# A change to a kernel

A Trainium2 kernel in raw Bass. Each change is traced through the code before it is run; then its result is given, and at the end why.

## The inputs

From the reference program:

~~~python
D_MODEL = 2048
BATCH = 1
SEQ = 256
DEPTH = 1
MLA_HEADS = 8
MLA_Q_RANK = 768
MLA_KV_RANK = 512
MLA_NOPE = 128
MLA_ROPE = 64
MLA_V = 128
ROPE_THETA = 10000.0
Q_BLOCK = 128
NSA_HEADS = 8
NSA_GROUPS = 2
NSA_HPG = NSA_HEADS // NSA_GROUPS
NSA_DK = 192
NSA_DV = 128
CMP_LEN = 32
CMP_STRIDE = 16
CMP_HIDDEN = 256
SLC_LEN = 64
SLC_TOPN = 16
WINDOW = 512
N_BRANCH = 3
NSA_Q_BLOCK = 64
REL_BUCKETS = 32
REL_MAX_DIST = 128
D_FF = 5632
EPS = 1e-6
MIX_WIDTH = MLA_HEADS * MLA_V + NSA_HEADS * NSA_DV
IN_SPLITS = (
    MLA_Q_RANK,
    MLA_KV_RANK,
    MLA_ROPE,
    NSA_HEADS * NSA_DK,
    N_BRANCH * NSA_GROUPS * NSA_DK,
    N_BRANCH * NSA_GROUPS * NSA_DV,
    NSA_HEADS * N_BRANCH,
)
D_IN = sum(IN_SPLITS)
kernel_name = 'hybrid_mla_nsa_macaron_adaln'
_drawn_inputs = setup_inputs
def setup_inputs(seed: int = 0) -> dict:
    key = jax.random.key(seed)
    keys = iter(jax.random.split(key, 40))
    L, D = DEPTH, D_MODEL
    def nrm(shape, s=1.0):
        return jax.random.normal(next(keys), shape, jnp.float32) * s
    def w(shape, fan_in, s=1.0):
        return nrm(shape, s * fan_in ** -0.5)
    def gain(shape):
        return 1.0 + nrm(shape, 0.02)
    return {
        'x': nrm((BATCH, SEQ, D)),
        'c': nrm((BATCH, D)),
        'w_ada': w((L, D, 9 * D), D, 0.5),
        'b_ada': nrm((L, 9 * D), 0.02),
        'norm_ffn1': gain((L, D)),
        'w1_gate': w((L, D, D_FF), D),
        'w1_up': w((L, D, D_FF), D),
        'w1_down': w((L, D_FF, D), D_FF),
        'norm_mix': gain((L, D)),
        'w_in': w((L, D, D_IN), D),
        'mla_q_norm': gain((L, MLA_Q_RANK)),
        'w_uq': w((L, MLA_Q_RANK, MLA_HEADS * (MLA_NOPE + MLA_ROPE)), MLA_Q_RANK),
        'mla_kv_norm': gain((L, MLA_KV_RANK)),
        'w_ukv': w((L, MLA_KV_RANK, MLA_HEADS * (MLA_NOPE + MLA_V)), MLA_KV_RANK),
        'pe_cmp_k': nrm((L, CMP_LEN, NSA_DK), 0.1),
        'w_cmp_k1': w((L, CMP_LEN * NSA_DK, CMP_HIDDEN), CMP_LEN * NSA_DK),
        'w_cmp_k2': w((L, CMP_HIDDEN, NSA_DK), CMP_HIDDEN),
        'pe_cmp_v': nrm((L, CMP_LEN, NSA_DV), 0.1),
        'w_cmp_v1': w((L, CMP_LEN * NSA_DV, CMP_HIDDEN), CMP_LEN * NSA_DV),
        'w_cmp_v2': w((L, CMP_HIDDEN, NSA_DV), CMP_HIDDEN),
        'rel_bias': nrm((REL_BUCKETS, NSA_HEADS), 0.1),
        'w_out': w((L, MIX_WIDTH, D), MIX_WIDTH),
        'norm_ffn2': gain((L, D)),
        'w2_gate': w((L, D, D_FF), D),
        'w2_up': w((L, D, D_FF), D),
        'w2_down': w((L, D_FF, D), D_FF),
        'norm_final': gain((D,)),
    }
def setup_inputs(seed=0):
    import zlib
    import numpy as np
    out = dict(_drawn_inputs(seed))
    spreads = {}
    factors = {'b_ada': 3.779,
     'norm_ffn1': 8.0,
     'norm_mix': 8.0,
     'mla_q_norm': 8.0,
     'mla_kv_norm': 8.0,
     'pe_cmp_k': 8.0,
     'w_cmp_k1': 3.644,
     'w_cmp_k2': 3.633,
     'pe_cmp_v': 40.092,
     'rel_bias': 24.502,
     'norm_ffn2': 23.001,
     'norm_final': 8.504}
    for name, (base, spread) in spreads.items():
        noise = np.random.default_rng([zlib.crc32(name.encode()), seed]).standard_normal(out[name].shape)
        drawn = base * np.exp(spread * noise) if base else spread * noise
        out[name] = __import__('jax').numpy.asarray(drawn.astype(out[name].dtype))
    for name, factor in factors.items():
        out[name] = (out[name] * factor).astype(out[name].dtype)
    return out
~~~

## The kernel

This version passes the check below. Parts that the changes do not touch are left out, as marked.

~~~python
from contextlib import ExitStack
import numpy as np
import concourse.bass as bass
from concourse import mybir
P = 128
F32 = mybir.dt.float32
F32R = mybir.dt.float32r
ALU = mybir.AluOpType
ACT = mybir.ActivationFunctionType
AX = mybir.AxisListType
D, SEQ, FF = 2048, 256, 5632
TT = SEQ // P
KD = D // P
KF = FF // P
CW = 512
Q_RANK, KV_RANK, ROPE, NOPE, VD = 768, 512, 64, 128, 128
HEADS = 8
DK = NOPE + ROPE
GROUPS, HPG = 2, 4
CMP_LEN, CMP_STRIDE, CMP_HID = 32, 16, 256
N_CMP = (SEQ - CMP_LEN) // CMP_STRIDE + 1
BUCKETS, MAX_DIST = 32, 128
EPS = 1e-6
SCALE = float(DK) ** -0.5
MASKED = -1e30
CMP_IN_REACH = [min(N_CMP, ((t + 1) * P - CMP_LEN) // CMP_STRIDE + 1) for t in range(TT)]
C_Q, C_KV, C_KR = 0, Q_RANK, Q_RANK + KV_RANK
C_NQ = C_KR + ROPE
C_NK = C_NQ + HEADS * DK
C_NV = C_NK + 3 * GROUPS * DK
C_NG = C_NV + 3 * GROUPS * VD
D_IN = C_NG + HEADS * 3
LAST_W = D_IN - (D_IN // CW) * CW
RING = 4
ADA_CHUNKS = 9 * D // CW
START_CHUNKS = 8
START_STEPS = 9
HALF = KD // 2
HALVES = 2 * START_CHUNKS
CMP_PANELS = 24
# ... lines 41 to 50 stand in the diff
def slot_of(stage, j, last):
    if stage in ("uq", "ukv"):
        return min(range(RING), key=lambda s: last[s])
    panels = STAGES[stage][1]
    whole = panels // RING * RING
    if panels == whole:
        return j % RING
    return j % RING if j < whole - RING else (j - whole + RING) % (RING - 1)
def count_panels():
    table, uses, last, n = {}, [0] * RING, [None] * RING, 0
    for stage, (units, panels) in STAGES.items():
        for u in range(units):
            for j in range(panels):
                s = slot_of(stage, j, last)
                uses[s] += 1
                table[stage, u, j] = (n, uses[s], last[s], s)
                last[s] = n
                n += 1
    return table
def ada_column(q):
    return (1 - q % 2) * (START_CHUNKS // 2) + q // 2 if q < START_CHUNKS else q
def count_chunks():
    of = {("start", u): [(u, u % 2)] for u in range(START_CHUNKS)}
    where = ([("gu0", u, [0]) for u in range(1, STAGES["gu0"][0])] + [("dn0", u, [0, 1]) for u in range(4)]
             + [("win", u, [(u - 1) % 2]) for u in (1, 2, 3)]
             + [("late", 0, [1]), ("late", 1, [0]), ("late", 2, [1])]
             + [("gu1", u, [0]) for u in range(1, 5)])
    q = START_CHUNKS
    for stage, u, accs in where:
        of[stage, u] = [(q + e, a) for e, a in enumerate(accs)]
        q += len(accs)
    assert q == ADA_CHUNKS
    before, steps, uses, last, step = {}, {}, [0, 0], [None, None], 0
    for (stage, u), chunks in of.items():
        for q, a in chunks:
            if stage in ("start", "dn0", "win") or (stage, u) == ("late", 2):
                before[q] = (uses[a], last[a], None if last[a] is None else steps[last[a]] + 1)
            else:
                before[q] = (uses[a], q - 1, step - KD + 1)
            uses[a] += 1
            last[a] = q
            steps[q] = step
            step += START_STEPS if stage == "start" else KD
    steps[ADA_CHUNKS] = step
    return of, before, steps
# ... lines 96 to 98 left out
class Unit:
# ... lines 100 to 112 left out
    def slot(self, j):
# ... lines 114 to 145 left out
def rope_table():
    inv = np.float32(10000.0) ** (-np.arange(0, ROPE, 2, dtype=np.float32) / np.float32(ROPE))
    ang = np.arange(SEQ, dtype=np.float32)[:, None] * inv[None, :]
    both = np.stack([np.cos(ang), np.sin(ang)], 1).astype(np.float32)
    return np.ascontiguousarray(both.reshape(TT, P, 2, ROPE // 2).transpose(1, 0, 2, 3))
def decoder_layer(nc, x, c, w_ada, b_ada, norm_ffn1, w1_gate, w1_up, w1_down, norm_mix, w_in,
# ... lines 152 to 167 left out
    with ExitStack() as ctx:
# ... lines 169 to 190 left out
        with ExitStack() as s:
            rope_tmp = sb("rope_tmp", [P, 4, HEADS // 2 * ROPE // 2], within=s)
# ... lines 193 to 204 left out
        with ExitStack() as s:
# ... lines 206 to 213 left out
            rope_sb = sb("rope_sb", [P, TT, 2, ROPE // 2], within=s)
# ... lines 215 to 230 left out
        with ExitStack() as s:
            proj = sb("proj", [P, TT, D_IN], within=s)
            q_mla = sb("q_mla", [P, TT, HEADS * DK], within=s)
# ... lines 234 to 238 left out
            with ExitStack() as s2:
                kpe128 = sb("kpe128", [P, CMP_LEN, 32], within=s2)
                kpe64 = sb("kpe64", [ROPE, CMP_LEN, 32], within=s2)
                vpe = sb("vpe", [P, CMP_LEN, 32], within=s2)
            kv_mla = sb("kv_mla", [P, TT, HEADS * 2 * P], within=s)
            with ExitStack() as s2:
# ... lines 245 to 249 left out
                w2k = sb("w2k", [P, 2, DK], within=s2)
# ... lines 251 to 256 left out
        pe_sb = sb("pe_sb", [CMP_LEN, DK + VD])
# ... lines 258 to 263 left out
        cw_ring = q_mla[:, :, :].rearrange("p t n -> p (t n)")
# ... lines 265 to 268 left out
        T_BANK, ADA_BANK, MISC_BANK = 4, 6, 7
# ... lines 270 to 284 left out
        nrm = {n: {m: sem(f"{m}_{n}") for m in to_rstd + to_T} for n in ("ffn1", "mix", "ffn2", "mla")}
# ... lines 286 to 290 left out
        A = {n: sem(n) for n in ("bias_landed", "kr_turned", "kr_copied",
# ... lines 292 to 294 left out
                                 "kpe_done", "cw_used", "hid_done", "hid_turned", "hidT_copied",
# ... lines 296 to 302 left out
        NBANKS = {"ffn1": 1, "mix": 3, "ffn2": 2, "mla": 2, "o": 3}
# ... lines 304 to 312 left out
        cw_landed = [sem(f"cw_landed{s}") for s in range(CMP_RING)]
# ... lines 314 to 332 left out
        def _(sp):
            def load(U, j, src, width=CW):
                free = U.slot_free(j)
                if free is not None:
                    sp.wait_ge(lo_done, free)
                dst = raw[:, U.slot(j), :].rearrange("p (k n) -> p k n", k=2)[:, :, 0:width]
                sp.dma_start(dst, src).then_inc(raw_landed[U.slot(j)], 16)
            def columns(w, k, U, width=CW):
                return w[:, k:k + 2, bass.ds(U.column(), width)]
            def load_ada(U, e, p):
                col = U.at(lambda u: ada_column(ADA_OF[U.stage, u][e][0]))
                q0, a = ADA_OF[U.stage, U.first][e]
                if p == 0:
                    if ADA_BEFORE[q0][1] is not None:
                        sp.wait_ge(acc_step, U.at(lambda u: ADA_BEFORE[ADA_OF[U.stage, u][e][0]][2]))
                    else:
                        sp.wait_ge(rows_set, 1)
                    sp.dma_start(b_row[0:1, a, :], b_ada[0:1, bass.ds(col * CW, CW)]).then_inc(b_landed[a], 16)
                if U.stage == "gu0":
                    sp.wait_ge(acc_step, ada_steps(U, e, max(0, 2 * (p - RING + 1))))
                else:
                    sp.wait_ge(acc_step, ada_steps(U, e, 2 * (p - RING + 1)))
                sp.dma_start(ada_raw[:, p % RING, :].rearrange("p (k n) -> p k n", k=2),
                             w_ada_t[:, 2 * p:2 * p + 2, bass.ds(col * CW, CW)]).then_inc(ada_landed[p % RING], 16)
            def load_unit(U, panel):
                chunks = ADA_OF.get((U.stage, U.first), [])
                for j in range(STAGES[U.stage][1]):
                    p = j - ada_after.get(U.stage, 0)
                    if 0 <= p < 8 * len(chunks):
                        load_ada(U, p // 8, p % 8)
                    panel(U, j)
            def gate_up(f):
                def panel(U, j):
                    load(U, j, columns((gate_w, up_w)[j % 2][f], j // 2 * 2, U))
                return panel
            def rows_of(w, width=CW):
                return lambda U, j: load(U, j, columns(w, 2 * j, U, width), width)
            def load_half(i):
                q, a = i // 2, i // 2 % 2
                col = ada_column(q) * CW
                if i % 2 == 0:
                    if ADA_BEFORE[q][1] is not None:
                        sp.wait_ge(acc_step, ADA_BEFORE[q][2])
                    else:
                        sp.wait_ge(rows_set, 1)
                    sp.dma_start(b_row[0:1, a, :], b_ada[0:1, col:col + CW]).then_inc(b_landed[a], 16)
                if i >= RING:
                    sp.wait_ge(half_used, i - RING + 1)
                k = i % 2 * HALF
                sp.dma_start(ada_half[:, i % RING, :].rearrange("p (k n) -> p k n", k=HALF),
                             w_ada_t[:, k:k + HALF, col:col + CW]).then_inc(half_landed[i % RING], 16)
            for q in range(START_CHUNKS // 2):
                for i in range(4 * q, 4 * q + 4):
                    load_half(i)
                for j in range(4 * q, 4 * q + 4):
                    gate_up(0)(Unit("gu0", 0), j)
            for U in units(sp, "gu0", 1, STAGES["gu0"][0]):
                load_unit(U, gate_up(0))
            load_unit(Unit("dn0", 0), rows_of(down_w[0]))
            for U in units(sp, "dn0", 1, STAGES["dn0"][0]):
                load_unit(U, rows_of(down_w[0]))
            for p in range(CMP_FIRST):
                load_unit(Unit("win", p), rows_of(w_in_t))
            sp.wait_ge(mm_done, Unit("dn0", D // CW - 1).done(KF // 2 - 1))
            sp.dma_start(w2k[:, :, :], tiles(w_cmp_k2[0])).then_inc(A["cmp_w_landed"], 16)
# ... lines 398 to 418 stand in the diff
            sp.dma_start(bias[:, :, :], bass.AP(tensor=bias_scratch, offset=P - 1,
                                                ap=[[(HEADS + 1) * 384 - 1, P], [384, HEADS + 1], [1, SEQ]]))\
                .then_inc(A["bias_landed"], 16)
            for i, (U, j, w) in enumerate(small[RING:]):
                rows_of(w)(U, j)
                if i < 8:
                    load_ada(Unit("late", 0), 0, i)
            def out_rows(U, j):
                load(U, j, columns(w_out_t, 2 * j, U))
            for j in range(RING):
                out_rows(Unit("wout", 0), j)
            for e in (1, 2):
                for p in range(8):
                    load_ada(Unit("late", e), 0, p)
            for j in range(RING, STAGES["wout"][1]):
                out_rows(Unit("wout", 0), j)
            for U in units(sp, "wout", 1, STAGES["wout"][0]):
                load_unit(U, out_rows)
            load_unit(Unit("gu1", 0), gate_up(1))
            for a, b in ((1, 5), (5, STAGES["gu1"][0])):
                for U in units(sp, "gu1", a, b):
                    load_unit(U, gate_up(1))
            load_unit(Unit("dn1", 0), rows_of(down_w[1]))
            sp.wait_ge(gat[2]["gate_b_done"], 4)
            sp.dma_start(final_b[:, :], norm_final.rearrange("(a n) -> a n", a=1).broadcast_to([P, D]))\
                .then_inc(final_b_landed, 16)
            for U in units(sp, "dn1", 1, STAGES["dn1"][0]):
                load_unit(U, rows_of(down_w[1]))
            for i, (t, c) in enumerate(FINAL_PIECES):
                sp.wait_ge(final_done, i + 1)
                sl = slice(c * CW, (c + 1) * CW)
                sp.dma_start(out_t[:, t, sl], x_sb[:, t, sl]).then_inc(stored, 16)
            sp.wait_ge(stored, 16 * TT * (D // CW))
        @block.gpsimd
        def _(pool):
            pool.memset(b_row[:, :, :], 0.0).then_inc(rows_set, 1)
            pool.memset(silu_pad[:, :, :], 0.0).then_inc(silu_pad_set, 1)
            pool.memset(ones[:, :], 1.0).then_inc(ones_set, 1)
            pool.wait_ge(rel_landed, 16)
            pool.wait_ge(rel_set, 2)
            pool.tensor_copy(rel_rep[:, :, :], rel_sb[:, :].unsqueeze(2).broadcast_to([BUCKETS + 1, HEADS + 1, P]))\
                .then_inc(rel_rep_set, 1)
            n_step = 0
            def rotate(t1, t2, cos, sin, tmp):
# ... lines 463 to 479 left out
            pool.memset(kT64[ROPE:P], 0.0).then_inc(A["pads_set"], 1)
            pool.memset(kc64[ROPE:P], 0.0).then_inc(A["pads_set"], 1)
# ... lines 482 to 486 left out
            pool.memset(krT[0:ROPE], 0.0).then_inc(A["pads_set"], 1)
            pool.wait_ge(A["pads_set"], 3)
            for r in range(5):
                round_lo("mla", r, cqT if r < 3 else ckvT, 2 * r if r < 3 else 2 * r - 6)
            half, hh = ROPE // 2, HEADS // 2
            pool.wait_ge(A["rope_landed"], 16)
            pool.wait_ge(mod_done, LATE)
            for t in range(TT):
                kr = proj[:, t, C_KR:C_KR + ROPE]
                rotate(kr[:, 0:half], kr[:, half:ROPE], rope_sb[:, t, 0, :], rope_sb[:, t, 1, :],
                       [rope_tmp[:, o, 0:half] for o in range(4)])
            pool.wait_ge(copied["uq"], 2 * STAGES["uq"][0])
            for t in range(TT):
                for h0 in (0, hh):
                    qr = q_mla[:, t, h0 * DK:(h0 + hh) * DK].rearrange("p (h d) -> p h d", h=hh)
                    cos, sin = (rope_sb[:, t, o, :].unsqueeze(1).broadcast_to([P, hh, half]) for o in range(2))
                    rotate(qr[:, :, NOPE:NOPE + half], qr[:, :, NOPE + half:DK], cos, sin,
                           [rope_tmp[:, o, :].rearrange("p (h d) -> p h d", h=hh) for o in range(4)])
        @block.tensor
        def _(pe):
# ... lines 507 to 510 left out
            def panel(U, j, T, k, bank, first, last, width=CW, tile_ready=None):
                signal_tile = last and U.stage in TILE_BASE
                pe.wait_ge(lo_done, U.done(j))
                s = U.slot(j)
# ... lines 515 to 546 left out
            def turn_norm(n, r, src):
# ... lines 548 to 554 left out
                for kk in range(2):
                    for t in range(TT):
                        dst = ps[:, T_BANK + r % nb, (kk * TT + t) * P:(kk * TT + t + 1) * P]
                        mm = pe.transpose(dst, src(2 * r + kk, t), ident[:, :])
# ... lines 559 to 566 left out
            def rounds_ahead(n, r, src=x_tile):
                ahead = r + NBANKS[n] - 1
                if r >= 1 and ahead < KD // 2:
                    turn_norm(n, ahead, src)
# ... lines 571 to 663 left out
            def first_rounds(n, src, added=None):
                for r in range(NBANKS[n]):
                    if added is not None:
                        pe.wait_ge(added, 2 * (r // 2) + 2)
                    turn_norm(n, r, src)
# ... lines 669 to 691 left out
            def beside_win(p, j):
                if (p, j) == (3, 2):
                    pe.transpose(ps[:, MISC_BANK, 0:32], pe_sb[:, 0:P], id32)
                    pe.transpose(ps[0:ROPE, MISC_BANK, 32:64], pe_sb[:, P:DK], id32)
                    pe.transpose(ps[:, MISC_BANK, 64:96], pe_sb[:, DK:DK + VD], id32).then_inc(A["pe_turned"], 1)
# ... lines 697 to 704 left out
                if p >= CMP_FIRST:
                    for m in cmp_after((p - CMP_FIRST) * STAGES["win"][1] + j):
                        compress(m)
            def compress(m):
                which, l0, slot = m // 8, m % 8 * 4, m % CMP_RING
                if m == 0:
                    pe.wait_ge(A["cmp_pads_set"], 3)
                if m % 8 == 0:
                    pe.wait_ge(A["kpe_done"], (4, 8, 12)[which])
                pe.wait_ge(cw_landed[slot], 16 * (m // CMP_RING + 1))
                blocks, rows = ((kpe128, P), (kpe64, ROPE), (vpe, P))[which]
                for l in range(4):
                    mm = pe.matmul(ps[32 * l:32 * l + 32, V_BANK if which == 2 else K_BANK, 0:CMP_HID], blocks[:, l0 + l, :],
                                   cw_ring[0:rows, (slot * 4 + l) * CMP_HID:(slot * 4 + l + 1) * CMP_HID],
                                   start=m in (0, 16), stop=m in (15, 23))
                mm.then_inc(A["cw_used"], 1)
# ... lines 721 to 726 left out
                mm.then_inc(A["v_turned_c"], 1)
            def turn_keys(r):
                k0 = C_NK + 2 * r * DK
                pe.wait_ge(copied["win"], win_copied((k0, k0 + 2 * DK)))
                for i in range(2):
                    for t in range(TT):
                        k0 = C_NK + (2 * r + i) * DK
                        cols = slice(i * SEQ + t * P, i * SEQ + (t + 1) * P)
                        pe.transpose(ps[:, T_BANK, cols], proj[:, t, k0:k0 + P], ident[:, :])
                        mm = pe.transpose(ps[0:ROPE, T_BANK + 1, cols], proj[:, t, k0 + P:k0 + DK], ident[:, :])
                mm.then_inc(A["k_turned"], 1)
            pe.wait_ge(mod_done, ADA_OF["win", 1][0][0])
            first_rounds("mix", x_tile, res["dn0"]["x_added"])
            for p, u in enumerate(WIN_ORDER):
                project_in(Unit("win", p), LAST_W if u == STAGES["win"][0] - 1 else CW)
            def turn_mla(r):
                if r == 0:
                    pe.wait_ge(A["kT_copied"], 3)
                    pe.wait_ge(A["kT64_copied"], 3)
                    pe.wait_ge(nrm["mla"]["xn_done"], 4)
                c0 = C_Q if r < 3 else C_KV - 6 * P
                turn_norm("mla", r, lambda k, t: proj[:, t, c0 + k * P:c0 + (k + 1) * P])
            n = GROUPS * N_CMP
            def turn_hidden():
                pe.wait_ge(A["hid_done"], 2)
                pe.wait_ge(A["pick_set"], 1)
                for i in range(4):
                    mm = pe.matmul(ps[:, 2, i * 32:(i + 1) * 32], hid[:, i // 2, i % 2 * P:(i % 2 + 1) * P],
                                   pick[:, :], start=True, stop=True)
                mm.then_inc(A["hid_turned"], 1)
            def compressed_keys():
                pe.wait_ge(A["hidT_copied"], 1)
                pe.wait_ge(A["cmp_w_landed"], 32)
                for rows, c0 in ((P, 0), (ROPE, P)):
                    for i in range(2):
                        mm = pe.matmul(ps[0:rows, 2, P + c0 // 4:P + c0 // 4 + n], w2k[:, i, c0:c0 + rows], hidT[:, i, :],
                                       start=i == 0, stop=i == 1)
                mm.then_inc(A["kc_mm"], 1)
            def compressed_values():
                for g in range(GROUPS):
                    for h in range(HPG):
                        for i in range(2):
                            mm = pe.matmul(ps[32 * h:32 * h + N_CMP, 6 + g, h * VD:(h + 1) * VD],
                                           hidT[:, 2 + i, g * N_CMP:(g + 1) * N_CMP], w2v[:, i, :],
                                           start=i == 0, stop=i == 1)
# ... lines 772 to 782 stand in the diff
                    L = STAGES[stage][1]
                    b = 2 * ((u + (stage == "ukv")) % 2)
                    def tile_ready(t):
                        if u >= 2:
                            pe.wait_ge(copied[stage], 2 * (u - 2) + t + 1)
                        elif stage == "ukv":
                            pe.wait_ge(copied["uq"], 2 * (u + 1) + t + 1)
                        elif u == 1:
                            pe.wait_ge(A["hidT_copied"], 1)
                            pe.wait_ge(A["kc_copied"], 2)
                    for j in range(L):
                        if u == 0:
                            pe.wait_ge(nrm["mla"]["T_lo_done"], n0 + j + 1)
                        panel(Unit(stage, u), j, T, 2 * j, b, j == 0, j == L - 1,
                              tile_ready=tile_ready if j == 0 else None)
            turn_ada(Unit("late", 0), 0)
            pe.wait_ge(copied["win"], 2 * STAGES["win"][0])
            pe.wait_ge(pool_step, 6 * TT)
            pe.wait_ge(A["hidT_copied"], 1)
            for t in range(TT):
                mm = pe.transpose(ps[:, T_BANK, t * P:(t + 1) * P], proj[:, t, C_KR - ROPE:C_KR + ROPE], ident[:, :])
            mm.then_inc(A["kr_turned"], 1)
            pe.wait_ge(A["kc_copied"], 2)
            pe.wait_ge(A["vc_copied"], 2 * HPG)
            pe.wait_ge(A["pads_set"], 3)
            def turn_q(u):
                nsa = u < NSA
                if nsa and u % 2:
                    return
                h = u // 2 if nsa else u - NSA
                e = h if nsa else HEADS + h
                if e == 0:
                    pe.wait_ge(A["kr_copied"], 1)
                else:
                    pe.wait_ge(A["qk_copied"], e)
                if e == HEADS:
                    pe.wait_ge(A["cmp_read"], TT)
                    pe.wait_ge(pool_step, 18 * TT)
                elif e > HEADS:
                    pe.wait_ge(A["qr_copied"], h)
                for t in range(TT):
                    cols = slice(t * P, (t + 1) * P)
                    cols2 = slice(SEQ + t * P, SEQ + (t + 1) * P)
                    if nsa:
                        q0 = C_NQ + h * DK
                        pe.transpose(ps[:, T_BANK, cols], proj[:, t, q0:q0 + NOPE], ident[:, :])
                        mm = pe.transpose(ps[:, T_BANK, cols2], proj[:, t, q0 + NOPE:q0 + NOPE + P], ident[:, :])
                    else:
                        pe.transpose(ps[:, T_BANK, cols], q_mla[:, t, h * DK:h * DK + NOPE], ident[:, :])
                        pe.transpose(ps[:, T_BANK, cols2], kv_mla[:, t, h * 2 * P:h * 2 * P + P], ident[:, :])
                        mm = pe.transpose(ps[:, T_BANK + 1, cols], q_mla[:, t, (h + 1) * DK - P:(h + 1) * DK], ident[:, :])
# ... lines 834 to 957 left out
        def _(act):
            def hi(U, j):
                s = U.slot(j)
# ... lines 961 to 988 left out
            def round_hi(n, r, T, k):
                if n == "o":
                    act.wait_ge(nrm[n]["turned"], r + 1)
                    src = ps[:, T_BANK + r % NBANKS[n], :]
                else:
                    act.wait_ge(nrm[n]["tmp_done"], r + 1)
                    src = norm_tmp[:, r % 2, :]
                if n == "ffn1":
                    act.wait_ge(mod_done, r // 2 * 2 + 2)
                    for kk in range(2):
                        at = src[:, kk * SEQ:(kk + 1) * SEQ]
# ... lines 1000 to 1002 left out
                if n in ("mix", "ffn2"):
                    for kk in range(2):
                        ins = act.activation(T[:, k + kk, :], src[:, kk * SEQ:(kk + 1) * SEQ], ACT.Identity,
                                             bias=shift_col(n, k + kk))
                else:
                    ins = act.activation(T[:, k:k + 2, :].rearrange("p k n -> p (k n)"), src, ACT.Copy)
# ... lines 1009 to 1030 left out
            dma(pe_sb[:, 0:DK], pe_cmp_k[0]).then_inc(const_landed, 16)
            dma(pe_sb[:, DK:DK + VD], pe_cmp_v[0]).then_inc(const_landed, 16)
# ... lines 1033 to 1073 left out
            act.wait_ge(x_landed, 16)
            for u in range(D // CW):
                x_squares("ffn1", None, Unit("dn0", u))
            for h in range(HEADS + 1):
                act.wait_ge(rev_mm, h + 1)
                act.activation(rev_b[:, h, :], ps[:, h % 4, 0:384], ACT.Copy, scale=1.0 / SCALE).then_inc(rev_done, 1)
            root("ffn1", TT)
            copy_rstd("ffn1", T_BANK)
            for j in range(0, KD, 4):
                hi(Unit("gu0", 0), j)
                round_hi("ffn1", j // 2, hT_hi, j)
                hi(Unit("gu0", 0), j + 1)
                round_hi("ffn1", j // 2 + 1, hT_hi, j + 2)
                hi(Unit("gu0", 0), j + 2)
                hi(Unit("gu0", 0), j + 3)
            for U in units(act, "gu0", 1, 4):
                gate_up_unit(0, U)
            act.wait_ge(rev_done, HEADS + 1)
            dma(bias_scratch.ap(), rev_b[:, :, :]).then_inc(rev_stored, 16)
            for U in units(act, "gu0", 4, FF // CW):
                gate_up_unit(0, U)
            down_unit(0, Unit("dn0", 0))
            for U in units(act, "dn0", 1, D // CW):
                down_unit(0, U)
            def copy_keys(r):
                act.wait_ge(A["k_turned"], r + 1)
                act.activation(kT128[:, 2 * r:2 * r + 2, :].rearrange("p k n -> p (k n)"), ps[:, T_BANK, :],
                               ACT.Copy).then_inc(A["kT_copied"], 1)
            def mla_squares():
                for i, (c0, w) in enumerate(((C_Q, Q_RANK), (C_KV, KV_RANK))):
                    for t in range(TT):
                        if i + t > 0:
                            act.wait_ge(nrm["mla"]["squares"], 2 * i + t)
                        act.activation(square_out[:, 0:w], proj[:, t, c0:c0 + w], ACT.Square,
                                       accum_out=stat[:, 0, 2 * i + t:2 * i + t + 1]).then_inc(nrm["mla"]["squares"], 1)
            def copy_hidden(i):
                act.wait_ge(A["cw_used"], (16, 24)[i])
                act.activation(hid[:, i, :], ps[:, (K_BANK, V_BANK)[i], 0:CMP_HID], ACT.Copy).then_inc(A["hid_done"], 1)
            def project_in(U):
                p = U.first
                for j in range(STAGES["win"][1]):
                    hi(U, j)
                    if j == 1:
                        copy_out("win", before(U), proj, 0)
                    if p in (3, 5, 6) and j == 5:
                        copy_keys((3, 5, 6).index(p))
                    if (p, j) == (8, 2):
                        mla_squares()
                    if (p, j) == (8, 4):
                        copy_hidden(0)
                    if (p, j) == (9, 2):
                        load_root_table()
                        root("mla", 4)
            fresh_unit("mix", Unit("win", 0), 1, res["dn0"]["x_added"], Unit("dn0", D // CW - 1))
# ... lines 1128 to 1147 stand in the diff
            def copy_small(i):
                stage, u = small_units[i]
                copy_out(stage, Unit(stage, u), q_mla if stage == "uq" else kv_mla, 2 * (i % 2))
            for i, (stage, u) in enumerate(small_units):
                if i > 0:
                    for j in range(STAGES[stage][1]):
                        hi(Unit(stage, u), j)
                    copy_small(i - 1)
            copy_small(len(small_units) - 1)
            act.wait_ge(A["kr_turned"], 1)
            act.activation(krT[ROPE:P, :], ps[ROPE:P, T_BANK, 0:SEQ], ACT.Copy).then_inc(A["kr_copied"], 1)
            def copy_q(u):
                nsa = u < NSA
                if nsa and u % 2:
                    return
                e = u // 2 if nsa else u - HEADS
                act.wait_ge(A["q_turned"], e + 1)
                if e >= 2:
                    act.wait_ge(A["scored"], 2 * e - 2 if e < HEADS + 2 else e + HEADS - 1)
                act.activation(qkT[:, e % 2, :], ps[:, T_BANK, :], ACT.Copy).then_inc(A["qk_copied"], 1)
            def exps(u):
                act.wait_ge(A["neg_done"], u + 1)
                for t in range(TT):
                    sl = slice(t * P, t * P + (t + 1) * P)
                    act.activation(probs[:, u % 2, sl], probs[:, u % 2, sl], ACT.Exp, bias=neg_max[:, u, t:t + 1],
                                   scale=SCALE, accum_out=row_sum[:, u, t:t + 1]).then_inc(A["exped"], 1)
            def copy_p(u):
                act.wait_ge(A["p_turned"], u + 1)
                if u >= 2:
                    act.wait_ge(A["pv_done"], u - 1)
                act.activation(probsT[:, u % 2, :], ps[:, 6 + u % 2, 0:3 * P], ACT.Copy).then_inc(A["pT_copied"], 1)
            last = NSA + HEADS
            for s in range(last + 3):
                if s < last:
                    copy_q(s)
                if 0 <= s - 1 < last:
                    exps(s - 1)
                if s == NSA + 3:
                    for t in range(TT):
                        act.wait_ge(A["cmp_ready"], t + 1)
                        pc = cmp_p[:, t, 0:SEQ].rearrange("p (h n) -> p h n", n=32)[:, :, 0:CMP_IN_REACH[t]]
                        act.activation(pc, pc, ACT.Exp, scale=SCALE).then_inc(A["cmp_exped"], 1)
                if s == last:
                    for t in range(TT):
                        act.wait_ge(A["cmp_turned"], t + 1)
# ... lines 1193 to 1219 left out
        def _(dve):
# ... lines 1221 to 1226 left out
            def lo(U, j):
                s = U.slot(j)
# ... lines 1229 to 1231 left out
            def add_ada(U, e, p):
                q = U.at(lambda u: ADA_OF[U.stage, u][e][0])
                q0, a = ADA_OF[U.stage, U.first][e]
                slot = p % RING
                dve.wait_ge(ada_landed[slot], U.at(lambda u: 16 * ada_use(ADA_OF[U.stage, u][e][0], p)))
                for kk in range(2):
# ... lines 1238 to 1244 left out
                    dve.scalar_tensor_tensor(acc[:, a, :], ada_raw[:, slot, kk * CW:(kk + 1) * CW], silu_c[:, k:k + 1],
# ... lines 1246 to 1288 left out
            def round_tmp(n, r):
                dve.wait_ge(nrm[n]["turned"], r + 1)
                if r >= 2:
                    dve.wait_ge(nrm[n]["T_lo_done"], r - 1)
                if r == 0 and n in RSTD_USE:
                    dve.wait_ge(rstd_b_done, RSTD_USE[n])
                for kk in range(2):
                    k = 2 * r + kk
                    dst, src = (a[:, kk * SEQ:(kk + 1) * SEQ]
                                for a in (norm_tmp[:, r % 2, :], ps[:, T_BANK + r % NBANKS[n], :]))
                    if n == "mla":
                        ins = dve.tensor_scalar(dst, src, v_cols[:, VROWS["q"] + k:VROWS["q"] + k + 1], None, ALU.mult)
                    else:
                        ins = dve.scalar_tensor_tensor(dst, src, scale_cols[:, k:k + 1], rstd_b[:, :], ALU.mult, ALU.mult)
                ins.then_inc(nrm[n]["tmp_done"], 1)
# ... lines 1304 to 1357 left out
            def first_features(i):
# ... lines 1359 to 1363 left out
                round_tmp("ffn1", 2 * i)
# ... lines 1365 to 1372 left out
            for i in range(START_CHUNKS // 2):
                sum_start(2 * i + 1)
                first_lo(4 * i)
                round_tmp("ffn1", 2 * i + 1)
# ... lines 1377 to 1382 left out
            def fresh_unit(U, n, scale, mods, per, prev):
# ... lines 1384 to 1387 left out
                for r in range(2):
                    round_tmp(n, r)
# ... lines 1390 to 1392 left out
                for j in range(2, STAGES[U.stage][1]):
                    if j % per == 0 and j // per >= 2:
                        round_tmp(n, j // per)
# ... lines 1396 to 1443 left out
            def copy_rope_keys(r):
                dve.wait_ge(A["k_turned"], r + 1)
                dve.tensor_copy(kT64[0:ROPE, 2 * r:2 * r + 2, :].rearrange("p k n -> p (k n)"), ps[0:ROPE, T_BANK + 1, :])\
                   .then_inc(A["kT64_copied"], 1)
            def copy_positions():
                dve.wait_ge(A["pe_turned"], 1)
                for i, rows in enumerate((P, ROPE, P)):
                    ins = dve.tensor_copy(peT[0:rows, i, :], ps[0:rows, MISC_BANK, 32 * i:32 * i + 32])
# ... lines 1452 to 1454 left out
            def add_position(i, rows, dst, src):
                for g in range(GROUPS):
                    for a in range(2):
                        ls = slice(16 * a, 16 * a + 16)
                        blocks = src(g)[:, 16 * a:16 * a + 16 * N_CMP].rearrange("p (n b) -> p b n", b=16)
                        dve.tensor_tensor(dst[:, ls, g * N_CMP:(g + 1) * N_CMP], blocks,
                                          peT[0:rows, i, ls].unsqueeze(2).broadcast_to([rows, 16, N_CMP]), ALU.add)\
                           .then_inc(A["kpe_done"], 1)
            dve.tensor_reduce(pick[:, :], ident[:, :].rearrange("p (l n) -> p n l", n=32), AX.X, ALU.add)\
               .then_inc(A["pick_set"], 1)
            def scale_mla():
                dve.wait_ge(nrm["mla"]["squares"], 4)
                rstd("mla", [(0, TT, Q_RANK), (TT, 2 * TT, KV_RANK)])
                for i, (c0, w) in enumerate(((C_Q, Q_RANK), (C_KV, KV_RANK))):
                    for t in range(TT):
                        at = proj[:, t, c0:c0 + w]
                        dve.tensor_scalar(at, at, stat[:, 5, 2 * i + t:2 * i + t + 1], None, ALU.mult)\
                           .then_inc(nrm["mla"]["xn_done"], 1)
            for p in range(1, STAGES["win"][0]):
                U = Unit("win", p)
                for j in range(8):
                    lo(U, j)
                    ada_between(U, j)
                    if j == 3 and p in (2, 3, 4):
                        sum_ada(before(U), 0)
                    if p in (3, 5, 6) and j == 5:
                        if p == 3:
                            copy_positions()
                        copy_rope_keys((3, 5, 6).index(p))
                    if (p, j) == (4, 0):
                        dve.wait_ge(A["kT_copied"], 1)
                        add_position(0, P, kpe128, lambda g: kT128[:, g, :])
                    if (p, j) == (4, 1):
                        dve.wait_ge(A["kT64_copied"], 1)
                        add_position(1, ROPE, kpe64, lambda g: kT64[0:ROPE, g, :])
                    if (p, j) == (4, 5):
                        dve.wait_ge(A["v_turned_c"], 1)
                        add_position(2, P, vpe, lambda g: ps[:, 2, g * SEQ:(g + 1) * SEQ])
                    if (p, j) == (9, 1):
                        scale_mla()
            for j in range(STAGES["uq"][1]):
                lo(Unit("uq", 0), j)
            then_wait(dve.memset(v_cmp[:, :, :], 0.0))
            n = GROUPS * N_CMP
            def copy_keys():
                dve.wait_ge(A["kc_mm"], 1)
                dve.tensor_copy(kc128[:, :], ps[:, 2, P:P + n]).then_inc(A["kc_copied"], 1)
                dve.tensor_copy(kc64[0:ROPE, :], ps[0:ROPE, 2, P + 32:P + 32 + n]).then_inc(A["kc_copied"], 1)
            def copy_values():
                dve.wait_ge(A["kc_mm"], 2)
                for g in range(GROUPS):
# ... lines 1506 to 1515 stand in the diff
            then_wait(dve.reciprocal(gates[:, :, :], gates[:, :, :]))
            small = [(stage, u, j) for stage in ("uq", "ukv") for u in range(STAGES[stage][0])
                     for j in range(STAGES[stage][1])]
            for i, (stage, u, j) in enumerate(small[STAGES["uq"][1]:]):
                lo(Unit(stage, u), j)
                if 0 <= i - 2 < 8:
                    add_ada(Unit("late", 0), 0, i - 2)
            sum_ada(Unit("late", 0), 0)
            def copy_qr(u):
                if u >= NSA:
                    e = u - HEADS
                    dve.wait_ge(A["q_turned"], e + 1)
                    dve.wait_ge(A["scored"], 2 * e - 2 if e < HEADS + 2 else e + HEADS - 1)
                    dve.tensor_copy(qrT[:, e % 2, :], ps[:, T_BANK + 1, 0:SEQ]).then_inc(A["qr_copied"], 1)
            def maxima(u):
                dve.wait_ge(A["scored"], u + 1)
                if u == 0:
                    dve.wait_ge(A["bias_landed"], 16)
                if u >= 2:
                    dve.wait_ge(A["p_turned"], u - 1)
                h = u // 2 if u < NSA else HEADS
                for t in range(TT):
                    sl = slice(t * P, t * P + (t + 1) * P)
                    dve.tensor_tensor_reduce(probs[:, u % 2, sl], ps[:, 2 + u % 2, sl], bias[:, h, (1 - t) * P:SEQ],
                                             1.0, -3e38, ALU.add, ALU.max, row_max[:, u, t:t + 1])\
                       .then_inc(A["maxed"], 1)
                dve.wait_ge(A["maxed"], 2 * u + 2)
                dve.tensor_scalar(neg_max[:, u, :], row_max[:, u, :], -SCALE, None, ALU.mult).then_inc(A["neg_done"], 1)
            def outputs(u):
                nsa = u < NSA
                h = u // 2 if nsa else u - NSA
                dve.wait_ge(A["exped"], 2 * u + 2)
                then_wait(dve.reciprocal(coef[:, u, :], row_sum[:, u, :]))
                if nsa:
                    then_wait(dve.tensor_tensor(coef[:, u, :], coef[:, u, :], gates[:, :, 3 * h + 1 + u % 2], ALU.mult))
                dve.wait_ge(A["pv_done"], u + 1)
                o = o_nsa if nsa else o_mla
                for t in range(TT):
                    dst, src = o[:, t, h * VD:(h + 1) * VD], ps[:, u % 2, t * P:(t + 1) * P]
                    if nsa and u % 2:
                        dve.wait_ge(A["o_done"], 2 * u)
                        ins = dve.scalar_tensor_tensor(dst, src, coef[:, u, t:t + 1], dst, ALU.mult, ALU.add)
                    else:
                        ins = dve.tensor_scalar(dst, src, coef[:, u, t:t + 1], None, ALU.mult)
# ... lines 1560 to 1676 left out
~~~

## The check

Each version is built for the chip and then run in the instruction-level simulator with its race detector on. The run must end, and the outputs must be finite and agree with the reference within bounds. A version can fail by a data race, a semaphore race, a deadlock, NaN or inf, wrong values, a read of memory that it has not written, or a refusal by the build. The simulator fills memory that was never written with NaN and refuses most reads of bytes that still belong to an earlier tile.

## Change 1, to the kernel above

~~~diff
--- before.py
+++ after.py
@@ -41,10 +41,11 @@
 CMP_RING = 3
 WIN_ORDER = (5, 6, 7, 8, 0, 1, 2, 3, 4, 9)
 CMP_FIRST = 4
+CMP_IN_WIN = 16
 def cmp_after(g):
-    return [m for m in range(CMP_PANELS) if 4 + 7 * m // 4 == g]
+    return [m for m in range(CMP_IN_WIN) if 4 + 5 * m // 2 == g]
 def cmp_load_after(g):
-    return [m for m in range(CMP_PANELS) if (m if m < CMP_RING else 7 * m // 4 + 5) == g]
+    return [m for m in range(CMP_IN_WIN) if (m if m < CMP_RING else 5 * m // 2 + 5) == g]
 STAGES = {"gu0": (FF // CW, KD), "dn0": (D // CW, KF // 2), "win": (D_IN // CW + 1, KD // 2),
           "uq": (HEADS * DK // CW, Q_RANK // P // 2), "ukv": (HEADS * 2 * P // CW, KV_RANK // P // 2),
           "wout": (D // CW, KD // 2), "gu1": (FF // CW, KD), "dn1": (D // CW, KF // 2)}
@@ -398,21 +399,27 @@
             sp.dma_start(w2v[:, :, :], tiles(w_cmp_v2[0])).then_inc(A["cmp_w_landed"], 16)
             k1 = w_cmp_k1[0].rearrange("(l d) n -> d l n", d=DK)
             v1 = w_cmp_v1[0].rearrange("(l d) n -> d l n", d=VD)
+            def load_cmp(m):
+                l0, slot = m % 8 * 4, m % CMP_RING
+                if m >= CMP_RING:
+                    sp.wait_ge(A["cw_used"], m - CMP_RING + 1)
+                rows, src = [(P, k1[0:P]), (ROPE, k1[P:DK]), (P, v1)][m // 8]
+                sp.dma_start(cw_ring[0:rows, slot * 2 * CW:(slot + 1) * 2 * CW].rearrange("p (l n) -> p l n", l=4),
+                             src[:, l0:l0 + 4, :]).then_inc(cw_landed[slot], 16)
             for p in range(CMP_FIRST, STAGES["win"][0]):
                 U = Unit("win", p)
                 for j in range(STAGES["win"][1]):
                     rows_of(w_in_t, LAST_W if WIN_ORDER[p] == STAGES["win"][0] - 1 else CW)(U, j)
                     for m in cmp_load_after((p - CMP_FIRST) * STAGES["win"][1] + j):
-                        l0, slot = m % 8 * 4, m % CMP_RING
-                        if m >= CMP_RING:
-                            sp.wait_ge(A["cw_used"], m - CMP_RING + 1)
-                        rows, src = [(P, k1[0:P]), (ROPE, k1[P:DK]), (P, v1)][m // 8]
-                        sp.dma_start(cw_ring[0:rows, slot * 2 * CW:(slot + 1) * 2 * CW].rearrange("p (l n) -> p l n", l=4),
-                                     src[:, l0:l0 + 4, :]).then_inc(cw_landed[slot], 16)
+                        load_cmp(m)
             small = [(Unit(stage, u), j, w) for stage, w in (("uq", w_uq_t), ("ukv", w_ukv_t))
                      for u in range(STAGES[stage][0]) for j in range(STAGES[stage][1])]
+            for m in range(CMP_IN_WIN, CMP_IN_WIN + CMP_RING):
+                load_cmp(m)
             for U, j, w in small[:RING]:
                 rows_of(w)(U, j)
+            for m in range(CMP_IN_WIN + CMP_RING, CMP_PANELS):
+                load_cmp(m)
             sp.wait_ge(mm_done, Unit("win", STAGES["win"][0] - 1).done(KD // 2 - 1))
             sp.dma_start(rope_sb[:, :, :, :], rope_c).then_inc(A["rope_landed"], 16)
             sp.wait_ge(rev_stored, 16)
@@ -772,11 +779,12 @@
                 mm.then_inc(A["kc_mm"], 1)
             turn_mla(0)
             turn_mla(1)
+            for r in range(2, 5):
+                for m in range(CMP_IN_WIN + 3 * r - 6, min(CMP_IN_WIN + 3 * r - 3, CMP_PANELS)):
+                    compress(m)
+                turn_mla(r)
             turn_hidden()
-            turn_mla(2)
-            turn_mla(3)
             compressed_keys()
-            turn_mla(4)
             compressed_values()
             for stage, T, n0 in (("uq", cqT, 0), ("ukv", ckvT, 3)):
                 for u in range(STAGES[stage][0]):
@@ -1128,20 +1136,18 @@
             for p in range(1, STAGES["win"][0]):
                 project_in(Unit("win", p))
             last_in = Unit("win", STAGES["win"][0] - 1)
-            copy_hidden(1)
             for j in range(STAGES["uq"][1]):
                 hi(Unit("uq", 0), j)
             copy_out("win", last_in, proj, 0, LAST_W)
             def mla_hi(r):
                 round_hi("mla", r, cqT[0] if r < 3 else ckvT[0], 2 * r if r < 3 else 2 * r - 6)
             mla_hi(0)
-            mla_hi(1)
+            for r in range(1, 5):
+                mla_hi(r)
+            copy_hidden(1)
             act.wait_ge(A["hid_turned"], 1)
             act.activation(hidT[:, :, :], ps[:, 2, 0:P].rearrange("p (i n) -> p i n", n=32)[:, :, 0:GROUPS * N_CMP], ACT.Silu)\
                .then_inc(A["hidT_copied"], 1)
-            mla_hi(2)
-            mla_hi(3)
-            mla_hi(4)
             act.wait_ge(copied["win"], 2 * STAGES["win"][0])
             act.activation(gates[:, :, :], proj[:, :, C_NG:D_IN], ACT.Exp, scale=-1.0).then_inc(A["gates_exp"], 1)
             small_units = [("uq", u) for u in range(STAGES["uq"][0])] + [("ukv", u) for u in range(STAGES["ukv"][0])]
@@ -1506,10 +1512,9 @@
                     for h in range(HPG):
                         rows, cols = slice(32 * h, 32 * h + N_CMP), slice(h * VD, (h + 1) * VD)
                         dve.tensor_copy(v_cmp[rows, g, cols], ps[rows, 6 + g, cols]).then_inc(A["vc_copied"], 1)
-            for r in range(4):
+            for r in range(5):
                 round_tmp("mla", r)
             copy_keys()
-            round_tmp("mla", 4)
             copy_values()
             dve.wait_ge(A["gates_exp"], 1)
             then_wait(dve.tensor_scalar(gates[:, :, :], gates[:, :, :], 1.0, None, ALU.add))
~~~

### Trace

**Step 1. The hunks.**
1. `CMP_IN_WIN = 16`. `cmp_after` and `cmp_load_after` now cover m = 0..15, with step 5m//2 in place of 7m//4.
2. Sync queue: `load_cmp(m)` replaces the inline load. Panels 16..18 are issued after the "win" loads and 19..23 after `small[:RING]`. It touches `cw_ring`, `cw_landed`, `cw_used`.
3. Tensor queue: `compress(16..23)` moves between `turn_mla` rounds 1 to 4. `turn_hidden` and `compressed_keys` move after round 4. `V_BANK`, banks 4 and 5, and bank 2 are involved.
4. Scalar queue: `copy_hidden(1)` moves from before the "uq" `hi` calls to after `mla_hi(4)`. The SiLU copy into `hidT` follows it.
5. Vector queue: `round_tmp("mla", 4)` moves ahead of `copy_keys()`.

**Step 2. The new schedule by hand.** In the "win" stage g = (p − 4)·8 + j, since `STAGES["win"][1]` is KD // 2 = 8 and `CMP_FIRST` is 4. It runs 0..47 for p = 4..9.

`4 + 5 * m // 2` gives:
- m = 0: 4; m = 1: 6; m = 2: 9; m = 3: 11
- m = 8: 24
- m = 12: 34; m = 13: 36; m = 14: 39; m = 15: 41

All sixteen fall inside 0..47, so no panel is lost. With the old formula m = 15 stood at 4 + 26 = 30 and m = 23 at 44. The key panels therefore end 11 steps later than before.

**Step 3. Do the loads keep up?** For m = 0, 1, 2 the load follows row panel g = 0, 1, 2. For m = 3 it follows g = 12 and waits `cw_used` ≥ 1, met by `compress(0)` at g = 4. For m = 15 it follows g = 42 and waits `cw_used` ≥ 13, met by `compress(12)` at g = 34.

The tensor queue needs that load after its panel 41, while the sync queue must first issue row panel 42. The raw ring has `RING = 4` slots, so panel 42 reuses the slot of an earlier panel, and freeing it is a matter of `lo_done` for that earlier panel. The load order alone makes no cycle.

**Step 4. Are the blocks ready?** `compress(0)` waits `kpe_done` ≥ 4, and the vector queue adds four at (4, 0). m = 8 needs 8, given by (4, 1), and m = 16 needs 12, given by (4, 5). These counts are all earned early and hold.

**Step 5. Who else waits on `cw_used` inside the stage?** `copy_hidden(i)` has `act.wait_ge(A["cw_used"], (16, 24)[i])`. The diff moves `copy_hidden(1)`, but the call for i = 0 stands untouched in the scalar `project_in`:

`if (p, j) == (8, 4): copy_hidden(0)`

Its place is p = 8, j = 4, that is g = 4·8 + 4 = 36, right after `hi(U, 4)`. It wants `cw_used` ≥ 16. Each `compress` adds one, so the value 16 needs `compress(0)` through `compress(15)`. With the old schedule the sixteenth came after panel 30, before 36. With the new one it comes after panel 41.

**Step 6. Can the tensor queue reach panel 41 while the scalar queue stands at 36?** The scalar queue is in order: the Trainium skill's PSUM page states that the ScalarE and VectorE queues are strict FIFO. So `hi` for g = 37 and later sits behind the wait.

On the tensor side, `panel` begins with `pe.wait_ge(lo_done, U.done(j))`, and that panel must read the high part of the split weights, which the scalar `hi(U, j)` makes. The bodies of `hi` and `lo` are left out. What the printed lines show is that `panel` waits only on `lo_done` at its head, that `hi` exists only on the scalar queue and is called once for every panel, and that `lo` is called for every panel on the vector queue. For the one `lo_done` wait to cover both halves, `lo` has to follow `hi` of the same panel; the low part is the remainder after the high part. Panel 37 therefore cannot become ready while the scalar queue waits.

The state at the standstill:
- Scalar: `hi` issued through g = 36, then waiting for `cw_used` ≥ 16.
- Vector: `lo` done through 36, held at 37 for `hi`.
- Tensor: panel 36 done and `compress(13)` done, so `cw_used` is 14. Held at panel 37 by `lo_done`.
- Sync: held soon after by slots that are not freed.

`compress(14)` and `compress(15)` lie after panels 39 and 41, behind that hold. Nothing else increments `cw_used`: the only printed increment is `mm.then_inc(A["cw_used"], 1)` in `compress`. The cycle is closed and does not depend on timing.

**Step 7. The remaining places, briefly.**

Sync tail: `load_cmp(16..18)` waits `cw_used` ≥ 14, 15, 16, met by `compress(13)` to `compress(15)`, and 19..23 wait up to 21, met by the compressions among `turn_mla(2..4)`. For r = 2, 3, 4 the ranges are 16..18, 19..21, 22..23, so all eight run. If `cw_used` moved, these waits would be met.

`cw_ring` aliases `q_mla`, 3·4·256 = 3072 words against 2·1536 = 3072. The first write of `q_mla` is `copy_small(0)` on the scalar queue, which follows `copy_hidden(1)` and its wait for 24. That overlay stays ordered.

`kv_mla` is allocated after the scope of `kpe128`, `kpe64` and `vpe` ends, so it may share their bytes. Its writes in `copy_small` come behind the same wait for 24.

Bank 2: `turn_hidden` waits `hid_done` ≥ 2, now later than round 4. `compressed_keys` waits `hidT_copied`, and the vector `copy_keys()` waits `kc_mm` after all five rounds. Scalar order there is `mla_hi(4)`, `copy_hidden(1)`, SiLU, and `mla_hi(4)` needs `tmp_done` from the vector round 4, now ahead of `copy_keys()`. The tail forms no cycle. The bank numbers `K_BANK` and `V_BANK` are in lines left out, so a bank conflict there stays unjudged.

**Step 8. Weighing.** The tail was moved consistently: its waits have their increments, and the aliased buffers stay guarded by the wait for 24. The fault lies in the stage before it. The spread was stretched from 7/4 to 5/2 panels, and the consumer of the key sums, `copy_hidden(0)` at (8, 4), kept its old place. The scalar queue would ask at step 36 for a compression that comes after step 41, and those five panels need the scalar queue. That would stop every schedule, and it is met before any code of the moved tail. No data race was found before that point in the printed lines. The forecast is a deadlock, resting on `lo` following `hi`, whose bodies are not printed.

Verdict before the run: it deadlocks (chance of passing: 3 in 100).

### Result

The version deadlocked.

~~~text
DeadlockException: Deadlock detected!
simulate(): machine quiescent with 54 timeline(s) still parked — deadlock:
  core 0 I-10652: parked on SemWait { wait: SyncWait { sync_type: semaphore, id: 104, ant_name: Some("hi_done"), wait_mode: sem_ge_imm, wait_value: Some(334), wait_reg: None }, receive_overhead_ns: 7 }
  core 0 I-1752: parked on SemWait { wait: SyncWait { sync_type: semaphore, id: 106, ant_name: Some("mm_done"), wait_mode: sem_ge_imm, wait_value: Some(344), wait_reg: None }, receive_overhead_ns: 35 }
[cut]
~~~

## Trying a fix

Steps 5 and 6 found it. By panel count, `hi_done` ≥ 334 is "win" panel (8, 5), g = 37, behind `copy_hidden(0)` at (8, 4); `mm_done` ≥ 344 fits the last "win" panel. The remaining message is cut. The copy must follow panel 41 on the scalar queue.

~~~diff
--- before.py
+++ after.py
@@ -1128,5 +1128,5 @@
                     if (p, j) == (8, 2):
                         mla_squares()
-                    if (p, j) == (8, 4):
+                    if (p, j) == (9, 4):
                         copy_hidden(0)
                     if (p, j) == (9, 2):
~~~

At (9, 4), g = 44, the scalar queue has issued `hi` for panels through 44, so panel 41 and `compress(15)` can finish; its load follows row panel 42, which is also reachable. `root("mla", 4)` at (9, 2) comes earlier, so the vector queue's `scale_mla` is not held. The key bank stays occupied longer, and the moved tail runs for the first time. `K_BANK`, `V_BANK` and pool lines left out are the remaining risk. Chance of passing: 82 in 100.

The patched version passed the check.

The pass confirms that the sixteen key sums are reachable before (9, 4) and that the moved tail runs; the patched version was not run on a chip. The patch cures the fault and keeps the whole change. It gives up the earlier evacuation of the key bank: the copy now sits eight steps later, three past panel 41. `K_BANK` and `V_BANK` stay unprinted, and no hunk was tested alone.

## Why change 1 failed

The rule comes from the code: a wait on an in-order queue must not stand ahead of work that its own increment needs. What protected these lines before was position alone: `compress(15)` followed panel 30, ahead of the copy at step 36.

A chip would likely hang as well: the PSUM page of the Trainium skill calls the ScalarE queue strict FIFO, and the missing increments have no other printed source. That is not run.

The trace in hindsight. The forecast was right. Steps 5 and 6 decided it, and both hold. Recounted, 5·15//2 = 37 gives 41, 5·13//2 = 32 gives 36, and the old 7·15//4 = 26 gives 30.

Step 6 rested on left-out bodies for `lo` following `hi`; the parked wait in the message supports that. Step 7 left the banks `K_BANK` and `V_BANK` open; the failing run stops before the moved tail and says nothing of them, while the patched version passed the simulator's check. Step 7 named no second fault, and none showed.

To carry over. When producers interleaved with a pipeline are spread over more steps, recompute the step of the last one and compare it with every fixed-step wait on their count, especially where the waiting queue itself feeds the later steps.
